# A change to a kernel

A Trainium2 kernel in raw Bass. Each change is traced through the code before it is run; then its result is given, and at the end why.

## The inputs

From the reference program:

~~~python
D_MODEL = 1024
BATCH = 1
SEQ = 512
DEPTH = 1
EPS = 1e-6
POOL_WINDOWS = (2, 4, 8, 16)
POOL_GROUPS = 4
POOL_WIDTH = D_MODEL // 2
POOL_GROUP_DIM = POOL_WIDTH // POOL_GROUPS
DN_HEADS = 8
DN_HEAD_DIM = 128
DN_WIDTH = DN_HEADS * DN_HEAD_DIM
CONV_WIDTH = 4
CHUNK = 64
PEER_HEADS = 8
N_KEYS = 128
N_EXPERTS = N_KEYS * N_KEYS
PEER_TOPK = 16
PEER_HALF = 128
PEER_QUERY_DIM = 2 * PEER_HALF
PEER_BLOCK = 64
SPLIT_POINTS = (
    POOL_WIDTH,
    POOL_WIDTH + 3 * DN_WIDTH,
    POOL_WIDTH + 4 * DN_WIDTH,
    POOL_WIDTH + 4 * DN_WIDTH + DN_HEADS,
    POOL_WIDTH + 4 * DN_WIDTH + 2 * DN_HEADS,
    POOL_WIDTH + 4 * DN_WIDTH + 2 * DN_HEADS + D_MODEL,
)
IN_COLS = POOL_WIDTH + 4 * DN_WIDTH + 2 * DN_HEADS + 2 * D_MODEL
HEAD_DIM = 64
NSA_HEADS = 8
NSA_KV_HEADS = 2
SWA_HEADS = 8
SWA_KV_HEADS = 2
CMP_BLOCK = 32
CMP_STRIDE = 16
CMP_HIDDEN = 256
SLC_BLOCK = 64
N_SELECT = 16
NSA_WINDOW = 512
SWA_WINDOW = 128
Q_BLOCK = 128
RMS_EPS = 1e-6
NEG = -1e30
def setup_inputs(seed=0):
    out = dict(first_inputs(seed))
    for name, value in second_inputs(seed + 1).items():
        if name != "x":
            out[name + "_2"] = value
    return out
def setup_inputs(seed=0):
    import zlib
    import numpy as np
    out = dict(_drawn_inputs(seed))
    spreads = {}
    factors = {'b_ada_2': 4.03, 'g_post_2': 2.67, 'pe_cmp_k_2': 64.0, 'pe_cmp_v_2': 8.0}
    for name, (base, spread) in spreads.items():
        noise = np.random.default_rng([zlib.crc32(name.encode()), seed]).standard_normal(out[name].shape)
        drawn = base * np.exp(spread * noise) if base else spread * noise
        out[name] = __import__('jax').numpy.asarray(drawn.astype(out[name].dtype))
    for name, factor in factors.items():
        out[name] = (out[name] * factor).astype(out[name].dtype)
    return out
~~~

## The kernel

This version passes the check below. Parts that the changes do not touch are left out, as marked.

~~~python
import numpy as np
import concourse.bass as bass
from concourse import mybir
from contextlib import ExitStack
D = 1024
S = 512
P = 128
KT = D // P
TT = S // P
HEADS = 8
HD = 128
TOPK = 16
# ... lines 13 to 29 left out
for _n, _w in (("mix_norm_w", KT), ("conv_w", 96), ("pool_scale", 4), ("a_log", 8), ("dt_bias", 8),
               ("dn_norm_w", 1), ("ffn_norm_w", KT), ("final_norm_w", KT), ("c", KT), ("b_ada", 24),
               ("g_pre", KT), ("g_post", KT), ("sinks", 8), ("pe_k", 16), ("pe_v", 16), ("pool_w", 512),
# ... lines 33 to 36 left out
STREAM = {}
_at = 0
for _n, _w in (("w_in", 52), ("pool_up", 4), ("dn_up", 8), ("mix_out", 8), ("query", 16),
               ("ada", 24), ("experts", 256), ("w_in_2", 37), ("v_tok", 4), ("cmp_k1", 4), ("cmp_v1", 4),
               ("o_nsa", 4), ("o_swa", 4), ("w_out", 8)):
    STREAM[_n] = _at
# ... lines 43 to 46 left out
        self.sem, self.names = sem, names
    def done(self, rnd, name):
        return rnd * len(self.names) + self.names.index(name) + 1
def program(nc, x_in, stream, params_in, consts_in, keys_in, out):
# ... lines 51 to 54 left out
    with ExitStack() as ctx:
        def sb(name, cols, dt=f32):
            return ctx.enter_context(nc.sbuf_tensor(name, [P, cols], dt))
        def sem(name):
            return ctx.enter_context(nc.semaphore(name))
# ... lines 60 to 68 left out
        work = sb("work", 31600)
        ps = ctx.enter_context(nc.psum_tensor("ps", [P, 8, 512], f32))
# ... lines 71 to 73 left out
        def param(name):
            a, w = PARAM[name]
            return params[:, a:a + w]
        ident, ones, upper, iota = (const(n) for n in ("ident", "ones", "upper", "iota"))
        def view(base, at, *dims):
            n = int(np.prod(dims))
            assert at + n <= base.shape[1], (at, dims)
            v = base[:, at:at + n]
            if len(dims) == 1:
                return v
            names = "abcd"[:len(dims)]
            return v.rearrange(f"p ({' '.join(names)}) -> p {' '.join(names)}", **dict(zip(names, dims)))
# ... lines 86 to 90 left out
        XT = view(acts, 0, KT, S)
        XN = view(acts, KT * S, KT, S)
        class Region:
            def __init__(self, base, at=0):
                self.base, self.at = base, at
            def take(self, *dims):
                v = view(self.base, self.at, *dims)
# ... lines 98 to 103 left out
        mod, g_eff = sm.take(24), sm.take(KT)
# ... lines 105 to 108 left out
        r1 = Region(work)
# ... lines 110 to 112 left out
        pool_tmp = Region(work, SIDE - 2 * (16 + S)).take(2, 16 + S)
# ... lines 114 to 124 left out
        slots = [Slot(Region(acts)), Slot(Region(work, SIDE))]
        IN_HI = -(-r1.at // 8) * 8
        r2 = Region(work)
# ... lines 128 to 131 left out
        V1, I1, I1F = r2.take(TT, 16, TOPK), r2.take(TT, 16, TOPK), r2.take(TT, 16, TOPK)
        TOP, POS, PF = r2.take(TT, 8, TOPK), r2.take(TT, 8, TOPK), r2.take(2, TT, 8, TOPK)
        SEL, EQ = r2.take(2, TT, 128), r2.take(2, 2048)
        GSUM = r2.take(TT, 8)
        TR = Region(work, 31600 - 1536)
# ... lines 137 to 142 stand in the diff
            return view(t, 0, *dims)
        UH, UL = split_at("up_hi", work_at, 0, GROUP, 1024), split_at("up_lo", work_at, 4096, GROUP, 1024)
        WH, WL = (split_at("act_hi", work_at, 8192, 2, GROUP, S), split_at("act_lo", work_at, 12288, 2, GROUP, S))
        GG = view(work, 16384, 2, 8, GROUP, BLOCK_T)
        XH, XL = split_at("x_hi", work_at, 20480, KT, S), split_at("x_lo", work_at, 24576, KT, S)
        GE = view(work, 28672, 2, S)
# ... lines 149 to 154 left out
        r5 = Region(work)
        QA, ZZ, GT2, KD = r5.take(8, S), r5.take(8, S), r5.take(16, S), r5.take(3, 2, S)
        at2 = r5.at
        SQ1 = view(work, 0, KT, S)
# ... lines 159 to 165 left out
        VT = Region(work, r5.at + KT * S).take(TT, 384)
        CB, HID = r5.take(2, 16, 62), r5.take(2, 2, 62)
        r6 = Region(work, at2)
        SS, PT = r6.take(3, TT, S), view(acts, KT * S, 2, TT, S)
        w_loaded = [sem(f"w_loaded_{s}") for s in range(RING)]
        tile_done = sem("tile_done")
        bank_free = [sem(f"bank_free_{b}") for b in range(4)]
# ... lines 173 to 198 left out
        sc_done, sc_ready, topk_done, cand_ready = (sem(n) for n in (
            "sc_done", "sc_ready", "topk_done", "cand_ready"))
        cand_used, eq_ready, eq_mul, sel_ready = sem("cand_used"), sem("eq_ready"), sem("eq_mul"), sem("sel_ready")
        i1f_ready = sem("i1f_ready")
# ... lines 203 to 208 stand in the diff
        gelu_done, w_done, y_done, acc_done = sem("gelu_done"), sem("w_done"), sem("y_done"), sem("acc_done")
        x_hi, x_lo, split_hi, split_lo, prod_done = (sem(n) for n in ("x_hi", "x_lo", "split_hi", "split_lo", "prod_done"))
        w_hi = sem("w_hi")
        norm_part, xn_hi, xn_lo = sem("norm_part"), sem("xn_hi"), sem("xn_lo")
# ... lines 213 to 237 left out
        def down_tile(g, e):
            return STREAM["experts"] + (e if g == 0 else 8 * g - 4 + e)
# ... lines 240 to 244 left out
        SPLIT_BEFORE = {STREAM["w_in"]: 0, STREAM["dn_up"]: IN_TILES, STREAM["w_in_2"]: IN_TILES + DN_TILES,
                        STREAM["o_nsa"]: IN_TILES + DN_TILES + IN2_TILES}
# ... lines 247 to 250 left out
        def _(sp):
# ... lines 252 to 255 left out
            with sp.Fori(0, loops) as i:
                for s in range(RING):
                    sp.wait_ge(tile_done, i * RING + (s + 1))
                    sp.dma_start(ring[:, s, :], stream[ds(i * RING + (RING + s), 1), :, :]
                                 .rearrange("o p n -> p (o n)")).then_inc(w_loaded[s], 16)
            for n in range(RING * (loops + 1), N_STREAM):
                sp.wait_ge(tile_done, n - RING + 1)
                sp.dma_start(ring[:, n % RING, :], stream[n, :, :]).then_inc(w_loaded[n % RING], 16)
        @block.gpsimd
        def _(pool):
            g_ = nc.gpsimd
            count = [0]
            def link(ins):
                count[0] += 1
                ins.then_inc(g_chain, 1)
                pool.wait_ge(g_chain, count[0])
# ... lines 272 to 274 left out
            for g in range(4):
                pool.wait_ge(bank_free[g], 1)
                src = XA[:, g, :]
                for x in range(g + 1):
                    dst = pool_tmp[:, x % 2, :]
                    link(g_.tensor_tensor(dst[:, 16:], src[:, 16:], src[:, 16 - 2 ** x:16 + S - 2 ** x], ALU.add))
                    src = dst
                link(g_.tensor_tensor(RS16, src[:, 16:32], first[:, g, :], ALU.mult))
                link(g_.tensor_tensor(RS16, RS16, XA[:, g, 16:32], ALU.subtract))
                link(g_.tensor_scalar(src[:, 16:], src[:, 16:], 1.0 / 2 ** (g + 1), None, ALU.mult))
                link(g_.tensor_tensor(XA[:, g, 16:], src[:, 16:], XA[:, g, 16:], ALU.subtract))
                link(g_.tensor_copy(XA[:, g, 16:32], RS16))
# ... lines 287 to 321 left out
            for d in range(KT):
                pool.wait_ge(bank_free[d % 4], (60 + d) // 4 + 1)
                g_.tensor_tensor(XN[:, d, :], GT[:, d, :], GT[:, 8 + d, :], ALU.add).then_inc(merged, 1)
            for h in range(8):
# ... lines 326 to 331 left out
                g_.tensor_tensor(CAND[:, :, 64:112].rearrange("p c (a b) -> p c a b", a=12),
                                 over(a[:, :, 4:16], 3, 4), over(b[:, :, 0:4], 2, 12), ALU.add).then_inc(cand_ready, 1)
# ... lines 334 to 359 left out
            for m in range(124, 129):
                pool.wait_ge(bank_free[m % 4], m // 4 + 1)
# ... lines 362 to 376 left out
            for d in range(KT):
                pool.wait_ge(bank_free[(137 + d) % 4], (137 + d) // 4 + 1)
                g_.tensor_tensor(XN[:, d, :], GT2[:, d, :], GT2[:, 8 + d, :], ALU.add).then_inc(merged, 1)
            pool.wait_ge(dup_done, 64)
        @block.scalar
        def _(act):
            def link(ins):
                a_count[0] += 1
                ins.then_inc(a_chain, 1)
                act.wait_ge(a_chain, a_count[0])
# ... lines 387 to 389 left out
            def tile_high(n0, t, dst, i=None):
                n, later = n0 + t, 0 if i is None else i
                act.wait_ge(w_loaded[n % RING], later * 16 + 16 * (n // RING + 1))
                if t >= 2:
                    act.wait_ge(tile_done, later * 8 + (n - 1))
                nc.scalar.activation(dst[:, t % 2, :], ring[:, n % RING, :], ACT.Copy).then_inc(tile_hi, 1)
            def x_high(k, src, dst):
                nc.scalar.activation(dst[:, k, :], src[:, k, :], ACT.Copy).then_inc(xn_hi, 1)
# ... lines 398 to 402 left out
            for q in range(4):
                act.dma_start(view(acts, q * 2 * S, 2 * S), x_in[:, q * 2 * S:(q + 1) * 2 * S]).then_inc(x_part[q], 16)
# ... lines 405 to 411 left out
            nc.scalar.activation(ea, param("a_log"), ACT.Exp).then_inc(silu_done, 2)
            nc.scalar.activation(BA_HI, param("w_ba"), ACT.Copy).then_inc(ba_hi, 1)
# ... lines 414 to 418 left out
            for m in range(4):
                act.wait_ge(tile_done, m + 1)
                tile_high(0, m + 2, W_HI1)
                take(m, XA[:, m, 16:], ACT.Copy).then_inc(bank_free[m % 4], 1)
            def raw_of(y, i=None):
                later = 0 if i is None else i * 8
                act.wait_ge(tile_done, later + (y + 5))
                tile_high(0, 6 + y, W_HI1, i)
                act.wait_ge(conv_done, later + (y + 1))
                take(4 + y, RAW[:, y % 2, 3:], ACT.Copy).then_inc(bank_free[y % 4], 1)
# ... lines 429 to 442 left out
            for u in range(8):
                act.wait_ge(tile_done, 29 + u)
                tile_high(0, 30 + u, W_HI1)
                take(28 + u, Z[:, u, :], ACT.Silu).then_inc(bank_free[u % 4], 1)
            act.wait_ge(pool_ready, 1)
            for u in range(16):
                act.wait_ge(tile_done, 37 + u)
                if 38 + u < IN_TILES:
                    tile_high(0, 38 + u, W_HI1)
                take(36 + u, GT[:, u, :], ACT.Sigmoid).then_inc(bank_free[u % 4], 1)
            for g in range(4):
                act.wait_ge(pooly_done, g + 1)
                nc.scalar.activation(XA[:, g, 16:], ps[:, 4 + g, :], ACT.Copy,
                                     scale=param("pool_scale")[:, g:g + 1]).then_inc(yt_ready, 1)
# ... lines 457 to 465 left out
            act.wait_ge(tile_done, 56)
# ... lines 467 to 471 left out
            for r in range(HEADS // 2):
# ... lines 473 to 487 left out
                def ktok(p, h, s, b):
                    act.wait_ge(dT[p].sem, dT[p].done(r, "turn"))
                    nc.scalar.activation(four(s.kt), ps[:, b, :], ACT.Copy).then_inc(dA[p].sem, 1)
# ... lines 491 to 497 left out
                def lts(p, h, s, b):
                    act.wait_ge(dT[p].sem, dT[p].done(r, "lt"))
                    nc.scalar.activation(four(s.df), ps[:, b + 1, :], ACT.Copy).then_inc(dA[p].sem, 1)
# ... lines 501 to 506 left out
                for l in range(1, LEVELS):
                    def x(p, h, s, b):
                        act.wait_ge(dT[p].sem, dT[p].done(r, f"x{l}"))
                        nc.scalar.activation(four(s.x), ps[:, b, :], ACT.Copy).then_inc(dA[p].sem, 1)
                    each(x)
                for c in range(TT):
                    def vn(p, h, s, b):
                        act.wait_ge(dT[p].sem, dT[p].done(r, f"v{c}"))
                        nc.scalar.activation(s.vn, ps[:, b + 1, 0:P], ACT.Copy).then_inc(dA[p].sem, 1)
                    each(vn)
                def osq(p, h, s, b):
# ... lines 518 to 521 left out
                    link(last)
# ... lines 523 to 527 left out
            act.dma_start(view(acts, 0, KT * S), x_in).then_inc(x_loaded, 16)
            z_high(3)
            nd = STREAM["dn_up"]
            for t in range(2):
                tile_high(nd, t, W_HID)
            for t in range(DN_TILES):
                act.wait_ge(tile_done, nd + t + 1)
# ... lines 535 to 539 left out
                else:
                    d = t - KT
                    act.wait_ge(bank_free[d % 4], (68 + d) // 4 + 1)
# ... lines 543 to 545 left out
            for hz in range(17):
                if hz < 16:
                    act.wait_ge(tile_done, STREAM["query"] + hz + 1)
                    take(76 + hz, QP[:, hz, :], ACT.Copy).then_inc(bank_free[hz % 4], 1)
                if hz:
# ... lines 551 to 554 left out
                    nc.scalar.activation(SC[:, q % 2, :, :].rearrange("p c t -> p (c t)"), ps[:, 4 + q % 4, :],
                                         ACT.Copy).then_inc(sc_ready, 1)
            act.wait_ge(gd_ready, 1)
            nc.scalar.activation(TOP.rearrange("p c h k -> p (c h k)"), view(CAND_FLAT, 0, 512), ACT.Exp)\
                .then_inc(ge_ready, 1)
            nc.scalar.activation(zero_exp[:, 0:1], ea[:, 0:1], ACT.Copy).then_inc(gate_out, 4)
            nc.scalar.activation(zero_exp[:, 1:2], ea[:, 0:1], ACT.Copy).then_inc(gate_written[0], 16)
            nc.scalar.activation(zero_exp[:, 2:3], ea[:, 0:1], ACT.Copy).then_inc(gate_written[1], 16)
            for n, dst in enumerate((I1T, I2T, GTT)):
                act.wait_ge(turned, n + 1)
                nc.scalar.activation(dst, ps[:, 4 + n, :], ACT.Copy).then_inc(turned_read, 1)
            nc.scalar.activation(XH.rearrange("p k t -> p (k t)"), view(acts, KT * S, KT * S), ACT.Copy)\
                .then_inc(x_hi, 1)
            with act.Fori(0, S // BLOCK_T // 2) as cc:
                for par in range(2):
                    act.wait_ge(gate_written[par], cc * 16 + 16)
                    with act.Fori(0, BLOCK_T // 16) as j:
                        for q in range(4):
                            act.wait_ge(token_mm, cc * (32 * 4) + j * 16 + (par * 64 + 4 * (q + 1) + 16))
                            nc.scalar.activation(
                                GB[:, par, :, ds(j * 16 + 4 * q, 4)],
                                ps[:, 4 + q, :].rearrange("p (t i) -> p i t", t=4), ACT.Copy)\
                                .then_inc(gate_out, 1)
# ... lines 578 to 583 stand in the diff
                act.wait_ge(w_loaded[n % RING], nth((16 * (n // RING + 1), 32), i))
                if freed is not None:
                    act.wait_ge(tile_done, nth((freed + 1, 16), i))
                nc.scalar.activation(dst, ring[:, n % RING, :], ACT.Copy).then_inc(split_hi, 1)
            def high_down(g, e, i=None):
# ... lines 589 to 594 left out
            def acts_of(g, e, i=None):
                act.wait_ge(tile_done, nth((down_tile(g, e) + 1, 16), i))
# ... lines 597 to 603 left out
                nc.scalar.activation(WH[:, g % 2, e, :], GE[:, e % 2, :], ACT.Copy).then_inc(w_hi, 1)
# ... lines 605 to 613 left out
            for e in range(2):
                high_down(0, e)
            for e in range(GROUP):
                if e < 2:
                    high_down(0, e + 2)
# ... lines 619 to 624 stand in the diff
                for g in range(2, 4):
                    step(g, i - 1)
            step(30)
            for e in range(GROUP):
                high_up(31, e)
# ... lines 630 to 637 left out
            n0 = STREAM["w_in_2"]
# ... lines 639 to 643 left out
            for u in range(16):
                act.wait_ge(tile_done, n0 + u + 1)
                tile_high(n0, u + 2, W_HI2)
                take(92 + u, QA[:, u, :] if u < 8 else ZZ[:, u - 8, :], ACT.Copy if u < 8 else ACT.Silu)\
                    .then_inc(bank_free[u % 4], 1)
            with act.Fori(0, 2) as i:
                for u in range(8):
                    act.wait_ge(tile_done, i * 8 + (n0 + 17 + u))
                    tile_high(n0, 18 + u, W_HI2, i)
                    take(108 + u, GT2[:, ds(i * 8 + u, 1), :].rearrange("p o t -> p (o t)"), ACT.Sigmoid)\
                        .then_inc(bank_free[u % 4], 1)
            for u in range(5):
                act.wait_ge(tile_done, n0 + 33 + u)
                tile_high(n0, 34 + u, W_HI2)
                take(124 + u, KK[:, u, :], ACT.Copy).then_inc(bank_free[u % 4], 1)
            for t in range(39, IN2_TILES):
                tile_high(n0, t, W_HI2)
            act.wait_ge(tile_done, STREAM["v_tok"] + 4)
            for c in range(TT):
                nc.scalar.activation(VT[:, c, :], ps[:, 4 + c, 0:384], ACT.Copy)
                nc.scalar.activation(gn[:, c, :], ps[:, 4 + c, 384:408], ACT.Sigmoid).then_inc(v_ready, 1)
            for kv in range(2):
                act.wait_ge(tile_done, STREAM["cmp_k1" if kv == 0 else "cmp_v1"] + 4)
# ... lines 667 to 670 left out
            nc.scalar.activation(KC[:, 0:62], ps[:, 0, 0:62], ACT.Copy)
            nc.scalar.activation(VC[0:NC_CMP, :, :].rearrange("p g d -> p (g d)"), ps[0:NC_CMP, 1, 0:128], ACT.Copy)\
                .then_inc(kc_ready, 1)
            def exps(u):
# ... lines 675 to 677 left out
                if kind == "swa":
                    nc.scalar.activation(esink[:, par, :], nm[:, par, :], ACT.Exp, bias=param("sinks")[:, h:h + 1])
# ... lines 680 to 685 left out
            def copies(u):
# ... lines 687 to 690 left out
                for x, (kt, tiles) in enumerate(turns(kind)):
# ... lines 692 to 695 left out
                    nc.scalar.activation(PT[0:m, par, kt, a:b], ps[0:m, 4 + chunk % 2, a:b], ACT.Copy)\
# ... lines 697 to 700 left out
            no = STREAM["o_nsa"]
# ... lines 702 to 713 left out
            for t in range(OUT_TILES):
                act.wait_ge(tile_done, no + t + 1)
# ... lines 716 to 721 left out
                if t >= 8:
                    take(145 + t - 8, ZZ[:, t - 8, :], ACT.Copy).then_inc(bank_free[(145 + t - 8) % 4], 1)
                    act.wait_ge(bank_free[(145 + t - 8) % 4], (145 + t - 8) // 4 + 1)
# ... lines 725 to 727 left out
            act.dma_start(out, view(acts, 0, KT * S)).then_inc(out_written, 16)
            act.wait_ge(out_written, 16)
        @block.vector
        def _(dve):
            v = nc.vector
            count = [0]
            def link(ins):
                count[0] += 1
                ins.then_inc(v_chain, 1)
                dve.wait_ge(v_chain, count[0])
# ... lines 738 to 771 left out
            v.tensor_tensor(BA_LO, param("w_ba"), BA_HI.bitcast(f32), ALU.subtract).then_inc(ba_lo, 1)
            for m in range(4):
                tile_low(0, m + 2, W_HI1)
            with dve.Fori(0, 3) as i:
                for u in range(8):
                    tile_low(0, 6 + u, W_HI1, i)
                    raw, y = RAW[:, u % 2, :], CONV[:, u % 2, :]
                    dve.wait_ge(bank_free[u % 4], i * 2 + (u // 4 + 2))
# ... lines 780 to 790 left out
            for d in range(KT):
                dve.wait_ge(tile_done, 53 + d // 2)
                v.tensor_tensor(GT[:, d, :], GT[:, d, :], ps[:, d % 4, :], ALU.mult).then_inc(bank_free[d % 4], 1)
# ... lines 794 to 809 left out
            for r in range(HEADS // 2):
# ... lines 811 to 816 left out
                def bank(b):
# ... lines 818 to 828 left out
                def vb(p, h, s, b):
                    dve.wait_ge(dT[p].sem, dT[p].done(r, "turn"))
                    v.tensor_tensor(s.vb, bank(b + 1), over(beta[:, :, h], 2, HD), ALU.mult).then_inc(dV[p].sem, 1)
                    v.tensor_tensor(s.gu, over(upper, 1, TT), over(g_log[:, :, h], 2, P), ALU.mult)\
                        .then_inc(dV[p].sem, 1)
                def bkk(p, h, s, b):
                    dve.wait_ge(dT[p].sem, dT[p].done(r, "gram"))
                    dve.wait_ge(dG[p].sem, dG[p].done(r, "mask"))
                    v.tensor_tensor(s.lk, bank(b + 2), s.lk, ALU.mult).then_inc(dV[p].sem, 1)
# ... lines 838 to 845 left out
                def upper_kq(p, h, s, b):
                    dve.wait_ge(dG[p].sem, dG[p].done(r, "etm"))
                    v.tensor_tensor(s.et, bank(b + 3), s.et, ALU.mult).then_inc(dV[p].sem, 1)
# ... lines 849 to 852 left out
                def t1(p, h, s, b):
                    dve.wait_ge(dT[p].sem, dT[p].done(r, "t1"))
                    v.tensor_copy(s.t, bank(b)).then_inc(dV[p].sem, 1)
# ... lines 856 to 872 left out
                for c in range(TT):
                    def r_(p, h, s, b):
                        dve.wait_ge(dT[p].sem, dT[p].done(r, f"pq{c}"))
                        v.scalar_tensor_tensor(s.r, ps[:, b, 0:P], nbeg[:, c, h:h + 1], s.vb[:, c, :],
                                               ALU.mult, ALU.add).then_inc(dV[p].sem, 1)
                    def so(p, h, s, b):
# ... lines 879 to 884 left out
                        if c < TT - 1:
                            dve.wait_ge(dV[p].sem, dV[p].done(r, f"s{c - 1}"))
                            v.scalar_tensor_tensor(s.state, s.state, s.egl[:, c:c + 1], ps[:, b + 1, 2 * P:3 * P],
                                                   ALU.mult, ALU.add).then_inc(dV[p].sem, 1)
                        link(v.tensor_scalar(s.t[:, c, :], ps[:, b, P:2 * P], egc[:, c, h:h + 1], None, ALU.mult))
                        v.tensor_tensor(s.t[:, c, :], s.t[:, c, :], o, ALU.add).then_inc(dV[p].sem, 1)
# ... lines 891 to 893 left out
                def dg(p, h, s, b):
                    dve.wait_ge(dA[p].sem, dA[p].done(r, "oroot"))
                    link(v.reciprocal(s.ors, s.ors))
                    v.tensor_tensor(s.lk, over(ident, 1, TT), over(s.ors, 2, P), ALU.mult).then_inc(dV[p].sem, 1)
                def fin(p, h, s, b):
                    dve.wait_ge(dT[p].sem, dT[p].done(r, "turn_o"))
                    v.scalar_tensor_tensor(Z[:, h, :], ps[:, b + 2, :], param("dn_norm_w"), Z[:, h, :],
# ... lines 901 to 903 left out
            nd = STREAM["dn_up"]
# ... lines 905 to 907 left out
            for d in range(KT):
                dve.wait_ge(tile_done, nd + d + 1)
                v.tensor_tensor(GT[:, 8 + d, :], GT[:, 8 + d, :], ps[:, d % 4, :], ALU.mult)\
                    .then_inc(bank_free[d % 4], 1)
# ... lines 912 to 914 left out
            for d in range(KT):
                if d + 10 < DN_TILES:
                    tile_low(nd, d + 10, W_HID)
                dve.wait_ge(tile_done, STREAM["mix_out"] + d + 1)
                v.tensor_tensor(XT[:, d, :], XT[:, d, :], ps[:, d % 4, :], ALU.add).then_inc(bank_free[d % 4], 1)
            for b in range(4):
                dve.wait_ge(bank_free[b], 19)
            norm(1, XT, XN, param("ffn_norm_w")).then_inc(norm_done, 1)
            i1u, posu = I1.bitcast(u32), POS.bitcast(u32)
            def top16(sources, spare, values, indices, sig):
                for c in range(TT):
                    last = v.max(values[c][:, 0:8], sources[c])
                link(last)
# ... lines 928 to 931 left out
                link(last)
                for c in range(TT):
                    last = v.max(values[c][:, 8:16], spare[c])
                link(last)
# ... lines 936 to 954 left out
            for dst, op, n in zip(bits, (ALU.logical_shift_right,) * 2 + (ALU.bitwise_and,) * 2, (4, 2, 12, 3)):
                last = v.tensor_scalar(dst, flat, n, None, op)
            link(last)
            first, second = (PF[:, z, :, :, :].rearrange("p c h k -> p (c h k)") for z in range(2))
            link(v.scalar_tensor_tensor(first, bits[1], 12.0, bits[0], ALU.subtract, ALU.max))
            link(v.scalar_tensor_tensor(second, first, 4.0, bits[2], ALU.is_lt, ALU.mult))
            link(v.tensor_tensor(second, second, bits[3], ALU.add))
            gtmp = view(CAND_FLAT, 0, TT, 8, TOPK)
# ... lines 963 to 972 left out
            for x in range(8):
                if x < 7:
                    eq(x + 1)
                c, z = divmod(x, 2)
# ... lines 977 to 985 stand in the diff
            v.tensor_tensor(TOP, TOP, over(GSUM, 3, TOPK), ALU.mult).then_inc(gate_ready, 1)
            dve.wait_ge(turned_read, 3)
            with dve.Fori(0, S // 16) as j:
                for u in range(0, 16, 4):
# ... lines 990 to 993 left out
            e0 = STREAM["experts"]
# ... lines 995 to 1013 left out
            def accumulate(g, i=None):
                n = e0 + 8 * g + 8 if g < 31 else e0 + 252
                for d in range(KT):
                    if d < KT - 1:
                        dve.wait_ge(y_done, nth((7 * g + d + 1, 14), i))
                    else:
                        dve.wait_ge(tile_done, nth((n + 4, 16), i))
                    dve.wait_ge(acc_done, nth((8 * g + d + 1, 16), i))
                    v.tensor_tensor(XT[:, d, :], XT[:, d, :], ps[:, 2 + d % 4, :], ALU.add).then_inc(acc_done, 1)
# ... lines 1023 to 1033 left out
            v.tensor_tensor(XL, XN, XH.bitcast(f32), ALU.subtract).then_inc(x_lo, 1)
            for e in range(2):
                low_down(0, e)
            for e in range(GROUP):
                if e < 2:
                    low_down(0, e + 2)
# ... lines 1040 to 1045 stand in the diff
            step(30)
            for e in range(GROUP):
                low_up(31, e)
            accumulate(31)
            dve.wait_ge(acc_done, 8 * 32 + 8)
            norm(2, XT, XT, param("final_norm_w"), final_part)
            dve.wait_ge(final_part, KT)
            link(norm(3, XT, XN, g_eff))
            for k in range(KT):
                v.tensor_scalar(XN[:, k, :], XN[:, k, :], mod[:, k:k + 1], None, ALU.add).then_inc(norm_part, 1)
            n0 = STREAM["w_in_2"]
# ... lines 1057 to 1060 left out
            with dve.Fori(0, 4) as i:
# ... lines 1062 to 1066 left out
            dve.wait_ge(tile_done, STREAM["v_tok"] + 4)
            for kv in range(2):
                for m in range(16):
                    last = v.tensor_scalar(CB[:, kv, m, :].rearrange("p (g n) -> p g n", g=2),
                                           XC[:, kv, :, 2 * m:2 * m + 16 * (NC_CMP - 1) + 1:16],
                                           param("pe_k" if kv == 0 else "pe_v")[:, m:m + 1], None, ALU.add)
                last.then_inc(cb_ready, 1)
            def scale(u):
# ... lines 1075 to 1080 left out
                for i in range(TT):
# ... lines 1082 to 1088 left out
                    last = v.scalar_tensor_tensor(SS[:, par, i, 0:w], bias, slope, ps[:, i, 0:w], ALU.mult, ALU.add)
# ... lines 1090 to 1094 left out
                link(last)
                if kind == "swa":
                    link(v.tensor_scalar(mx[:, par, :], mx[:, par, :], NSA_SCALE, param("sinks")[:, h:h + 1],
# ... lines 1098 to 1101 left out
            def factors(u):
# ... lines 1103 to 1105 left out
                if kind == "swa":
                    link(v.tensor_tensor(den[:, par, :], den[:, par, :], esink[:, par, :], ALU.add))
                    v.reciprocal(fac[:, par, :], den[:, par, :]).then_inc(at_fac, 1)
                    return
                link(v.reciprocal(fac[:, par, :], den[:, par, :]))
                b = ("cmp", "slc", "win").index(kind) * 8 + h
                if kind == "cmp":
                    link(v.tensor_tensor(fac[:, par, :], fac[:, par, :], const("seen"), ALU.mult))
# ... lines 1114 to 1121 left out
            no = STREAM["o_nsa"]
# ... lines 1123 to 1140 left out
            for t in range(8):
                dve.wait_ge(tile_done, no + t + 1)
                for d in (2 * t, 2 * t + 1):
                    v.tensor_tensor(GT2[:, d, :], GT2[:, d, :], ps[:, (129 + d) % 4, :], ALU.mult)\
                        .then_inc(bank_free[(129 + d) % 4], 1)
# ... lines 1146 to 1151 left out
            norm(4, ZZ, ZZ, param("g_post")).then_inc(norm_done, 1)
# ... lines 1153 to 1158 left out
        def _(pe):
            def mm(o, lhsT, rhs, start=True, stop=True):
                return nc.tensor.matmul(o, lhsT, rhs, start=start, stop=stop, skip_group_check=True)
            def weights(n):
                pe.wait_ge(w_loaded[n % RING], 16 * (n // RING + 1))
                return ring[:, n % RING, :]
            def project(n, m, x):
                w = weights(n)
                pe.wait_ge(bank_free[m % 4], m // 4)
                for k in range(KT):
                    last = mm(ps[:, m % 4, :], w[:, k * P:(k + 1) * P], x[:, k, :], k == 0, k == KT - 1)
                last.then_inc(tile_done, 1)
# ... lines 1171 to 1174 left out
            def project_split(n0, t, m, j, wh, x, i=None):
                s = (n0 + t) % RING
                pe.wait_ge(tile_lo, nth((SPLIT_BEFORE[n0] + t + 1, 8), i))
                if m >= 4:
                    pe.wait_ge(bank_free[m % 4], m // 4 if i is None else i * 2 + m // 4)
# ... lines 1180 to 1185 left out
                last.then_inc(tile_done, 1)
            def project_half(n, m, x):
                w = weights(n)
                for o in range(2):
                    pe.wait_ge(bank_free[(m + o) % 4], (m + o) // 4)
# ... lines 1191 to 1193 left out
                last.then_inc(tile_done, 1)
            def project_half_split(n0, t, m, k0):
                s = (n0 + t) % RING
                pe.wait_ge(tile_lo, SPLIT_BEFORE[n0] + t + 1)
                for o in range(2):
                    pe.wait_ge(bank_free[(m + o) % 4], (m + o) // 4)
# ... lines 1200 to 1204 left out
                last.then_inc(tile_done, 1)
            def sum_squares(j, sq):
# ... lines 1207 to 1213 left out
                mm(ps[:, 7, :], ones, RS[:, :]).then_inc(norm_bc, 1)
# ... lines 1215 to 1223 left out
            for g in range(4):
                mm(ps[:, 4 + g, :], param("pool_w")[:, g * P:(g + 1) * P], XA[:, g, 16:]).then_inc(pooly_done, 1)
            pe.wait_ge(yt_ready, 4)
            for u in range(4):
                project_half(STREAM["pool_up"] + u, 52 + 2 * u, XA[:, :, 16:])
# ... lines 1229 to 1237 left out
            mm(ps[:, 5, 0:TT * 8], upper, g_log.rearrange("p c h -> p (c h)")).then_inc(gc_done, 1)
            pe.wait_ge(gc_ready, 1)
            for r in range(HEADS // 2):
# ... lines 1241 to 1243 left out
                def sumsq(p, h, s, b):
                    pe.wait_ge(dA[p].sem, dA[p].done(r, "sq"))
                    for x in range(8):
                        last = mm(ps[:, b, x:x + 1], s.sq[:, x // 4, (x % 4) * P:(x % 4 + 1) * P], ones[:, 0:1])
                    last.then_inc(dT[p].sem, 1)
                def spread(p, h, s, b):
                    pe.wait_ge(dV[p].sem, dV[p].done(r, "rd"))
                    mm(ps[:, b, :], ones, s.sq[:, 0, :])
                    mm(ps[:, b + 1, :], ones, s.sq[:, 1, :]).then_inc(dT[p].sem, 1)
                def four(bank, lhsT, rhs=None):
                    for c in range(TT):
                        o = ps[:, bank, c * P:(c + 1) * P]
                        last = mm(o, lhsT(c), rhs(c)) if rhs else nc.tensor.transpose(o, lhsT(c), ident)
# ... lines 1257 to 1265 left out
                def decay(p, h, s, b):
                    pe.wait_ge(dV[p].sem, dV[p].done(r, "gu"))
                    pe.wait_ge(dA[p].sem, dA[p].done(r, "ktok"))
                    mm(ps[:, b, :], ones, s.gu.rearrange("p c t -> p (c t)")).then_inc(dT[p].sem, 1)
# ... lines 1270 to 1278 left out
                for l in range(1, LEVELS):
# ... lines 1280 to 1283 left out
                    def tx(p, h, s, b):
                        pe.wait_ge(dA[p].sem, dA[p].done(r, f"x{l}"))
                        for c in range(TT):
                            if l < LEVELS - 1:
                                mm(ps[:, b + 2, c * 64:(c + 1) * 64], s.tt[:, c, :], pair_side(s.x[:, c, :], l, 0))
                        for c in range(TT):
                            last = mm(ps[:, b + 3, c * 64:(c + 1) * 64], s.x[:, c, :], pair_side(s.tt[:, c, :], l, 1))
# ... lines 1291 to 1293 left out
                for c in range(TT):
                    def pq(p, h, s, b):
                        pe.wait_ge(dV[p].sem, dV[p].done(r, f"o{c - 1}"))
                        mm(ps[:, b, 0:P], QKV[:, 8 + h, c * P:(c + 1) * P], s.state)
                        mm(ps[:, b, P:2 * P], QKV[:, h, c * P:(c + 1) * P], s.state).then_inc(dT[p].sem, 1)
                    def vnew(p, h, s, b):
                        pe.wait_ge(dV[p].sem, dV[p].done(r, f"r{c}" if c else f"u{LEVELS - 1}"))
                        mm(ps[:, b + 1, 0:P], s.tt[:, c, :], s.r if c else s.vb[:, 0, :]).then_inc(dT[p].sem, 1)
                    def outs(p, h, s, b):
                        pe.wait_ge(dA[p].sem, dA[p].done(r, f"vn{c}"))
                        pe.wait_ge(dG[p].sem, dG[p].done(r, "kdec"))
                        last = mm(ps[:, b + 1, P:2 * P], s.et[:, c, :], s.vn)
                        if c < TT - 1:
                            last = mm(ps[:, b + 1, 2 * P:3 * P], s.kt[:, c, :], s.vn)
# ... lines 1308 to 1316 left out
            for u in range(8):
                project_split(STREAM["dn_up"], u, 60 + u, X_DELTA, W_HID, (Z_HI, Z_LO))
            for u in range(8, 16):
                project_split(STREAM["dn_up"], u, 60 + u, X_MERGED, W_HID, (M_HI1, X_LO))
# ... lines 1321 to 1323 left out
            for hz in range(17):
                if hz < 16:
                    project(STREAM["query"] + hz, 76 + hz, XN)
                if hz:
                    q = hz - 1
                    pe.wait_ge(bank_free[(76 + q) % 4], (76 + q) // 4 + 1)
                    if q >= 4:
                        pe.wait_ge(sc_ready, q - 3)
# ... lines 1332 to 1343 stand in the diff
                    last = nc.tensor.transpose(ps[:, bank, c * P:(c + 1) * P], SEL[:, z, c, :], ident)
                last.then_inc(turned, 1)
            pe.wait_ge(gate_ready, 1)
            for c in range(TT):
# ... lines 1348 to 1354 stand in the diff
                        pe.wait_ge(gated_a, j * 4 + (u // 4 + 1))
# ... lines 1356 to 1362 stand in the diff
                    if g or e >= 2:
                        pe.wait_ge(gelu_done, nth((4 * g + e - 1, 8), i))
                    for k in range(KT):
                        ks = slice(k * P, (k + 1) * P)
                        last = three(ps[:, e % 2, :], DH[:, e % 2, ks], DL[:, e % 2, ks], XH[:, k, :], XL[:, k, :],
                                     k == 0, k == KT - 1)
                    last.then_inc(tile_done, 1)
            def expert_out(g, i=None):
                pe.wait_ge(split_lo, nth((8 * g + SPLIT_U[3] + 1 if g < 31 else 256, 16), i))
                pe.wait_ge(w_done, nth((4 * g + 4, 8), i))
                for d in range(KT):
                    pe.wait_ge(acc_done, nth((8 * g + d + 5, 16), i))
                    dd = slice(d * P, (d + 1) * P)
                    for e in range(GROUP):
                        last = three(ps[:, 2 + d % 4, :], UH[:, e, dd], UL[:, e, dd], WH[:, g % 2, e, :],
                                     WL[:, g % 2, e, :], e == 0, e == GROUP - 1)
                        if d == KT - 1:
                            last.then_inc(tile_done, 1)
# ... lines 1381 to 1386 stand in the diff
                    expert_out(g, i)
            hidden(31)
            expert_out(30)
            expert_out(31)
            for j in (2, 3):
                sum_squares(j, XN)
            n0 = STREAM["w_in_2"]
            for t in range(5):
                project_split(n0, t, 92 + t, X_IN2, W_HI2, (X_HI2, X_LO))
            with pe.Fori(0, 4) as i:
                for u in range(8):
                    project_split(n0, 5 + u, 97 + u, X_IN2, W_HI2, (X_HI2, X_LO), i)
            for j in range(4):
                t, n = 37 + j, STREAM["v_tok"] + j
# ... lines 1401 to 1408 left out
                last.then_inc(tile_done, 1)
            for kv in range(2):
                pe.wait_ge(cb_ready, kv + 1)
                pe.wait_ge(v_ready, 4)
                for m in range(16):
                    w = weights(STREAM["cmp_k1" if kv == 0 else "cmp_v1"] + m // 4)
                    for a in range(2):
                        last = mm(ps[:, 4 + 2 * kv + a, 0:62], w[:, (m % 4) * 256 + a * P:(m % 4) * 256 + (a + 1) * P],
                                  CB[:, kv, m, :], m == 0, m == 15)
                    if m % 4 == 3:
                        last.then_inc(tile_done, 1)
            pe.wait_ge(hid_ready, 2)
            for b in range(4):
                pe.wait_ge(bank_free[b], (129 - b + 3) // 4)
            for half in range(2):
                for a in range(2):
                    mm(ps[half * 64:(half + 1) * 64, 0, 0:62], param("w_cmp_k2")[:, a * 64:(a + 1) * 64],
                       HID[:, 0, a, :], a == 0, a == 1)
            for g in range(2):
                for a in range(2):
                    last = mm(ps[0:NC_CMP, 1, g * 64:(g + 1) * 64], HID[:, 1, a, g * NC_CMP:(g + 1) * NC_CMP],
                              param("w_cmp_v2")[:, a * 64:(a + 1) * 64], a == 0, a == 1)
# ... lines 1431 to 1433 left out
            def scores(u):
# ... lines 1435 to 1437 left out
                p0, t = 64 * (h % 2), h // 2 + (4 if kind == "swa" else 0)
                for i in range(TT):
                    q = QA[p0:p0 + 64, t, i * P:(i + 1) * P]
                    w, k0 = key_cols(kind, i)
                    if kind == "cmp":
                        k = KC[p0:p0 + 64, (h // 4) * NC_CMP:(h // 4 + 1) * NC_CMP]
                    else:
                        k = KD[p0:p0 + 64, ("slc", "win", "swa").index(kind), h // 4, k0:k0 + w]
                    last = mm(ps[:, i, 0:w], q, k)
# ... lines 1447 to 1461 left out
            def values(u):
                kind, h = UNITS[u]
                par, p0, t = u % 2, 64 * (h % 2), h // 2 + (4 if kind == "swa" else 0)
# ... lines 1465 to 1467 left out
                o = ps[p0:p0 + 64, 6 + t % 2, :]
                if kind == "cmp":
                    last = mm(o, VC[0:NC_CMP, h // 4, :], PT[0:NC_CMP, par, 0, :], True, False)
                elif kind == "swa":
                    for i in range(TT):
                        for kt in range(max(0, i - 1), i + 1):
                            v = VT[:, kt, 256 + (h // 4) * 64:256 + (h // 4 + 1) * 64]
                            last = mm(o[:, i * P:(i + 1) * P], v, PT[:, par, kt, i * P:(i + 1) * P],
                                      kt == max(0, i - 1), kt == i)
                else:
                    b = 0 if kind == "slc" else 128
                    for kt in range(TT):
                        v = VT[:, kt, b + (h // 4) * 64:b + (h // 4 + 1) * 64]
                        last = mm(o[:, kt * P:], v, PT[:, par, kt, kt * P:], False, kind == "win" and kt == TT - 1)
# ... lines 1482 to 1531 left out
    one = {k: v[0] for k, v in a.items()}
# ... lines 1533 to 1568 left out
    both = np.stack([one["peer_keys_1"], one["peer_keys_2"]], axis=1)
# ... lines 1570 to 1586 left out
~~~

## The check

Each version is built for the chip and then run in the instruction-level simulator with its race detector on. The run must end, and the outputs must be finite and agree with the reference within bounds. A version can fail by a data race, a semaphore race, a deadlock, NaN or inf, wrong values, a read of memory that it has not written, or a refusal by the build. The simulator fills memory that was never written with NaN and refuses most reads of bytes that still belong to an earlier tile. The race detector takes semaphore waits and drains, with what follows from them, as order. Queue order serves between TensorE's matmuls and transposes, except in the row-tile case below; on another engine it does not order a compute instruction's write after an earlier compute instruction's read, whatever the distance. It also counts as data races, when nothing orders them, two engines on one PSUM bank and 32-partition quadrant, reads included; two matmuls from different row tiles of one tiling mode into one bank and quadrant; and two Pool instructions in which different Q7 cores both read or both write the same 16 partitions, the cores being counted from each operand's start partition. A wait on an engine's compute instruction covers its earlier compute instructions. Most reads of SBUF or PSUM bytes last written under another tensor's name are refused, padding included.

## Change 1, to the kernel above

~~~diff
--- before.py
+++ after.py
@@ -137,6 +137,8 @@
         I1T, I2T, GTT = TR.take(S), TR.take(S), TR.take(S)
         r3 = Region(work)
         ONE_A, ONE_B = r3.take(16, P), r3.take(16, P)
+        ADA_PART = (0, 32)
+        ADA_ROWS = view(work, 0, 16 * P)
         GB = r3.take(2, EXPERTS_A, BLOCK_T)
         def split_at(name, base, at, *dims):
             t = nc.alloc_sbuf_tensor_at(name, [P, int(np.prod(dims))], mybir.dt.float32r, offset=base + 4 * at)
@@ -203,6 +205,7 @@
         gd_ready, ge_ready, gate_ready = sem("gd_ready"), sem("ge_ready"), sem("gate_ready")
         turned, turned_read = sem("turned"), sem("turned_read")
         onehot_a, onehot_b, gated_a = sem("onehot_a"), sem("onehot_b"), sem("gated_a")
+        ada_rows, ada_turned = sem("ada_rows"), sem("ada_turned")
         token_mm, gate_out = sem("token_mm"), sem("gate_out")
         gate_written = [sem(f"gate_written_{p}") for p in range(2)]
         gate_loaded = [sem(f"gate_loaded_{p}") for p in range(2)]
@@ -578,6 +581,11 @@
                     act.wait_ge(gate_out, cc * 32 + (16 * (par + 1) + 4))
                     act.dma_start(gate_dram[ds(cc * 2 + par, 1), :, :, :].rearrange("o p i t -> p (o i t)"),
                                   GB[:, par, :, :].rearrange("p i t -> p (i t)")).then_inc(gate_written[par], 16)
+            act.wait_ge(tile_done, STREAM["ada"] + 24)
+            for p0, n in zip(ADA_PART, (16, 8)):
+                last = nc.scalar.activation(ADA_ROWS[p0:p0 + 1, 0:n * P],
+                                            ps[p0:p0 + 1, 0:n // 4, :].rearrange("p b n -> p (b n)"), ACT.Copy)
+            last.then_inc(ada_rows, 1)
             act.wait_ge(x_lo, 1)
             e0 = STREAM["experts"]
             def high(n, dst, freed, i):
@@ -619,6 +627,7 @@
                 acts_of(0, e)
             for e in range(2):
                 high_down(1, e)
+            act.wait_ge(ada_turned, 1)
             step(0)
             step(1)
             with act.Fori(1, 15) as i:
@@ -977,9 +986,6 @@
                 dve.wait_ge(eq_mul, x + 1)
                 v.tensor_reduce(SEL[:, z, c, :], EQ[:, x % 2, :].rearrange("p (n j) -> p n j", j=16),
                                 AX.X, ALU.add).then_inc(sel_ready, 1)
-            dve.wait_ge(tile_done, STREAM["ada"] + 24)
-            link(v.tensor_tensor(mod, ps[:, 3, 0:24], param("b_ada"), ALU.add))
-            link(v.scalar_tensor_tensor(g_eff, mod[:, 8:16], 1.0, param("g_pre"), ALU.add, ALU.mult))
             dve.wait_ge(ge_ready, 1)
             link(v.tensor_reduce(GSUM, TOP, AX.X, ALU.add))
             link(v.reciprocal(GSUM, GSUM))
@@ -1040,6 +1046,11 @@
                 weigh(0, e)
             for e in range(2):
                 low_down(1, e)
+            dve.wait_ge(ada_turned, 1)
+            for bank, a, b in ((6, 0, 16), (7, 16, 24)):
+                last = v.tensor_tensor(mod[:, a:b], ps[:, bank, a:b], param("b_ada")[:, a:b], ALU.add)
+            link(last)
+            link(v.scalar_tensor_tensor(g_eff, mod[:, 8:16], 1.0, param("g_pre"), ALU.add, ALU.mult))
             with dve.Fori(0, 15) as i:
                 for g in range(2):
                     step(g, i)
@@ -1332,12 +1343,6 @@
                     for c in range(TT):
                         last = mm(ps[:, 4 + q % 4, c * P:(c + 1) * P], QP[:, q, c * P:(c + 1) * P], keys[:, q, :])
                     last.then_inc(sc_done, 1)
-            pe.wait_ge(bank_free[3], 23)
-            for u in range(24):
-                w = weights(STREAM["ada"] + u)
-                for k in range(KT):
-                    last = mm(ps[:, 3, u:u + 1], w[:, k * P:(k + 1) * P], param("c")[:, k:k + 1], k == 0, k == KT - 1)
-                last.then_inc(tile_done, 1)
             for z, bank in ((0, 4), (1, 5)):
                 for c in range(TT):
                     pe.wait_ge(sel_ready, 8)
@@ -1348,7 +1353,7 @@
                 last = nc.tensor.transpose(ps[:, 6, c * P:(c + 1) * P], TOP[:, c, :, :].rearrange("p h k -> p (h k)"), ident)
             last.then_inc(turned, 1)
             pe.wait_ge(turned_read, 3)
-            with pe.Fori(0, S // 16) as j:
+            def gate_tokens(j):
                 for u in range(16):
                     if u % 4 == 0:
                         pe.wait_ge(gate_out, j * 4 + (u // 4 + 1))
@@ -1356,7 +1361,18 @@
                         pe.wait_ge(onehot_b, j * 4 + (u // 4 + 1))
                     mm(ps[:, 4 + u // 4, (u % 4) * P:(u % 4 + 1) * P], ONE_B[:, u, :], ONE_A[:, u, :])\
                         .then_inc(token_mm, 1)
-            pe.wait_ge(x_lo, 1)
+            for b in range(4):
+                pe.wait_ge(bank_free[b], 23)
+            for t in range(24):
+                w = weights(STREAM["ada"] + t)
+                p0 = ADA_PART[t // 16]
+                for k in range(KT):
+                    last = mm(ps[p0:p0 + 1, t // 4 % 4, (t % 4) * P:(t % 4 + 1) * P], param("c")[:, k:k + 1],
+                              w[:, k * P:(k + 1) * P], k == 0, k == KT - 1)
+                last.then_inc(tile_done, 1)
+                gate_tokens(t)
+            with pe.Fori(24, S // 16) as j:
+                gate_tokens(j)
             def hidden(g, i=None):
                 for e in range(GROUP):
                     pe.wait_ge(split_lo, nth((8 * (g - 1) + SPLIT_D[e] + 1 if g else e + 1, 16), i))
@@ -1381,6 +1397,11 @@
                     if d < KT - 1:
                         last.then_inc(y_done, 1)
             hidden(0)
+            pe.wait_ge(ada_rows, 1)
+            for t in range(24):
+                p0 = ADA_PART[t // 16]
+                last = mm(ps[:, 6 + t // 16, t:t + 1], ADA_ROWS[p0:p0 + 1, (t % 16) * P:(t % 16 + 1) * P], ones[p0:p0 + 1, 0:1])
+            last.then_inc(ada_turned, 1)
             with pe.Fori(0, 15) as i:
                 for g in range(2):
                     hidden(g + 1, i)
~~~

### Trace

1. Hunks in order.
- New `ADA_PART = (0, 32)`; `ADA_ROWS`, a view of `work` columns 0..2047, the columns of `ONE_A`.
- New semaphores `ada_rows`, `ada_turned`.
- ScalarE, after the gate loop: waits `tile_done`, copies PSUM partition 0 banks 0..3 and partition 32 banks 0..1 into `ADA_ROWS`, increments `ada_rows`.
- ScalarE: `wait_ge(ada_turned, 1)` before `step(0)`.
- VectorE: the early `mod`/`g_eff` block and its `tile_done` wait go.
- VectorE: `mod` is read from banks 6 and 7 after `ada_turned`.
- TensorE: the ada matmuls into bank 3 go, with `wait_ge(bank_free[3], 23)`.
- TensorE: the token loop body becomes `gate_tokens(j)`.
- TensorE: ada matmuls with swapped operands into banks 0..3, interleaved with `gate_tokens(t)`; `pe.wait_ge(x_lo, 1)` is removed.
- TensorE: 24 turning matmuls into banks 6 and 7 after `hidden(0)`.

2. Ada matmuls. The stationary operand is `param("c")[:, k:k + 1]` (K=128, M=1), the moving one is 128 columns of `w`, and the output is one partition by 128 fp32. t=0: partition 0, bank 0, columns 0..127. t=15: partition 0, bank 3, columns 384..511. t=16: partition 32, bank 0. t=23: partition 32, bank 1, columns 384..511. Output starts 0 and 32 are legal column tiles. Each group of eight k finishes before the next starts, and per the Trainium skill, "PSUM — Partial Sum Buffer", a later first matmul clears written-bits and leaves data, so finished groups keep their sums. Are banks 0..3 free? The last users are projections 88..91; projection 88 is the 23rd use of bank 0 (88//4+1), likewise 89..91 for banks 1..3, so `wait_ge(bank_free[b], 23)` covers ScalarE's `take`.

3. Token loop and `tile_done`. `S // 16` is 32: `gate_tokens(0..23)` unrolled, then `Fori(24, 32)`. Waits are `j * 4 + (u // 4 + 1)`: 1 for j=0, u=0; 97 for j=24; 128 for j=31, u=12, the same sequence as before. `STREAM["ada"]` = 52+4+8+8+16 = 88; `tile_done` rises from 88 to 112 over the 24 tiles, matching ScalarE's wait for 112. TensorE consumes stream tiles in unchanged order, and the loader's refills of the ring wait only on `tile_done`, so `weights(88 + t)` cannot close a cycle with the token loop.

4. ScalarE copy into `ADA_ROWS`. First copy: partition 0, 2048 columns from banks 0..3. Second: partition 32, 1024 columns from banks 0..1; both ranges were written in step 2. Is `ONE_A` still in use? ScalarE's last gate wait is cc=3, j=3, par=1, q=3 if `BLOCK_T` is 64: 384+48+64+16+16 = 528. `token_mm` gets 512 increments from 32×16 matmuls; the constant 16 is an offset whose source is left out, which gives 528. That wait covers the last matmul reading `ONE_A`, and that matmul waited on the one-hot producers through the waits in `gate_tokens`. `ADA_ROWS` is read under the name `work`, the name it is written under.

5. Does `hidden(0)` overwrite banks 0 and 1 while ScalarE copies them? `hidden(0)` starts with `wait_ge(split_lo, e + 1)`. ScalarE's `high` instructions come after the copies on its queue and increment `split_hi`; a wait on an engine's compute instruction covers its earlier compute instructions. The body of `low_down` is left out; its instruction subtracts the high part and so needs `split_hi`. On that chain the copies precede `hidden(0)`.

6. The removed `pe.wait_ge(x_lo, 1)`. `hidden(0)` reads `XH` and `XL`. On VectorE the `XL` subtraction precedes `low_down(0, e)`, which increments `split_lo`, so TensorE's wait on `split_lo` covers `XL`. ScalarE also keeps `act.wait_ge(x_lo, 1)` ahead of `high`, and the `XH` copy is earlier on that same queue.

7. Aliasing of `ADA_ROWS` with `UH`. `UH` is `split_at("up_hi", work_at, 0, GROUP, 1024)`, the same bytes under another name. If ScalarE wrote `UH` between the copy and TensorE's read, the read would be refused. The printed ScalarE prologue holds `high_down`, `acts_of(0, e)` and `high_down(1, e)`, then `wait_ge(ada_turned, 1)`, then `step(0)`. `acts_of` writes `WH` (offset 8192 on) and uses `GE` (28672 on). `high_up` appears in print only after `step(30)`, and its place inside `step` is left out; `step(0)` lies behind the `ada_turned` wait. `UL` begins at 4096, past column 2047. Deadlock: `ada_turned` needs `hidden(0)` and `ada_rows`; `hidden(0)` needs `split_lo` up to 4 and `gelu_done` up to 2, all produced before the new waits of ScalarE and VectorE.

8. Turning matmuls. t=0: `ADA_ROWS[0:1, 0:128]` (K=1, M=128) by `ones[0:1, 0:1]`, output bank 6 column 0 on 128 partitions. t=15: bank 6 column 15. t=16: `ADA_ROWS[32:33, 0:128]` by `ones[32:33, 0:1]`, bank 7 column 16. t=23: columns 896..1023, bank 7 column 23. Both operands start on the same partition, as the row tile position demands. Do two row tiles meet in one bank? Row tile 0 writes only bank 6, row tile 32 only bank 7. Earlier writers of these banks are the K=128 gate matmuls; ScalarE's reads of banks 6 and 7 precede the copy that increments `ada_rows`, so `wait_ge(ada_rows, 1)` orders both.

9. Does one increment cover both row tiles? `last.then_inc(ada_turned, 1)` sits on t=23, row tile 32. The Trainium skill, "TensorE: Matmul & The Clock Gate", states matmuls start and end in program order, so an increment on the last tile is sound, and the check lets a wait on a compute instruction cover the engine's earlier compute instructions. VectorE's read of bank 6 and ScalarE's later `UH` write both follow that wait.

10. VectorE reads. `ps[:, 6, 0:16]` and `ps[:, 7, 16:24]` are exactly the written columns; one PSUM input each. The two adds write disjoint parts of `mod`; `link(last)` precedes the `g_eff` read of `mod[:, 8:16]`. Column t holds c·w_t over partitions, the value the old code put in `ps[:, 3, u]`. Apart from the `g_eff` read of `mod[:, 8:16]`, `mod` and `g_eff` are first read after `accumulate(31)`. Who writes banks 6 and 7 next? `hidden` uses 0..1, `expert_out` 2..5; `sum_squares(2, XN)` reaches bank 7 after `expert_out(31)`, which waits on `acc_done` from VectorE instructions later than these reads. Meanwhile ScalarE's printed PSUM work in this phase does not name banks 6 or 7; what `acts_of` reads is left out, while `hidden` fills banks 0 and 1.

11. Removed VectorE wait on `tile_done` 112. Following it are `wait_ge(ge_ready, 1)` and gate work that touches no ada data. The transposes into banks 4 and 5 lose `bank_free[3]`; they keep `sel_ready` 8, which follows the top-k work on the scores that ScalarE copied from banks 4..7. `expert_out(0)` writes banks 2 and 3 after `ada_rows` has been waited on.

12. Weighing. No printed line shows an unordered access, an unmet count or an illegal operand. The riskiest new accesses are `hidden(0)` writing banks 0 and 1 after ScalarE's copy, closed by `pe.wait_ge(split_lo, ...)` through `split_hi`, and the reuse of `UH` bytes, closed by `act.wait_ge(ada_turned, 1)`. Both chains pass through bodies left out, which leaves a race as the residual risk. The version should pass.

Verdict before the run: it passes the check (chance of passing: 72 in 100).

### Result

The version passed the check.

## Why change 1 passed

A near version failed with a data race:

~~~text
PsumBankConflict: PSUM bank conflict (core 0): PE WRITE(ps) and the earlier PE WRITE(ps) both use PSUM bank 6, partitions 0-31, and nothing orders them: the earlier instruction is PE instruction #3843 and engine PE is only synchronized with PE instructions through #3779. PSUM collision: two Tensor Engine matmuls from different row tiles (stationary operands at SBUF partitions 0 and 32, tiling mode 32x128) write the same PSUM bank quadrant (partitions 0-127 and 0-127) without ordering. The PE array runs different row tiles of one tiling mode concurrently; on trn2 this is NRT error 1004 (PSUM_COLLISION) at 4 or more fp32 columns per matmul and silently wrong sums at 1-2 columns.
[cut]
~~~

From that version to this one:

~~~diff
--- before.py
+++ after.py
@@ -1048,5 +1048,7 @@
                 low_down(1, e)
             dve.wait_ge(ada_turned, 1)
-            link(v.tensor_tensor(mod, ps[:, 6, 0:24], param("b_ada"), ALU.add))
+            for bank, a, b in ((6, 0, 16), (7, 16, 24)):
+                last = v.tensor_tensor(mod[:, a:b], ps[:, bank, a:b], param("b_ada")[:, a:b], ALU.add)
+            link(last)
             link(v.scalar_tensor_tensor(g_eff, mod[:, 8:16], 1.0, param("g_pre"), ALU.add, ALU.mult))
             with dve.Fori(0, 15) as i:
@@ -1399,5 +1401,5 @@
             for t in range(24):
                 p0 = ADA_PART[t // 16]
-                last = mm(ps[:, 6, t:t + 1], ADA_ROWS[p0:p0 + 1, (t % 16) * P:(t % 16 + 1) * P], ones[p0:p0 + 1, 0:1])
+                last = mm(ps[:, 6 + t // 16, t:t + 1], ADA_ROWS[p0:p0 + 1, (t % 16) * P:(t % 16 + 1) * P], ones[p0:p0 + 1, 0:1])
             last.then_inc(ada_turned, 1)
             with pe.Fori(0, 15) as i:
~~~

The weakest place is the set of 24 turning matmuls. Their stationary operand `ADA_ROWS[p0:p0 + 1, ...]` starts at partition 0 for t = 0..15 and at partition 32 for t = 16..23, so they run in two row tiles, and each writes 128 output partitions.

The rule comes from the check, the message and the Trainium skill, "PSUM — Partial Sum Buffer": two TensorE writes from different row tiles of one tiling mode into one bank and quadrant collide unless software orders them, and queue order does not.

The near version wrote all 24 columns to `ps[:, 6, t:t + 1]`. Its message names two PE writes in bank 6, partitions 0-31, with stationary operands at SBUF partitions 0 and 32, the two values of `ADA_PART`; #3843 is likely one of t = 0..15. With one column per matmul, the message gives silently wrong sums as the effect on trn2 (not run).

Here `ps[:, 6 + t // 16, t:t + 1]` sends row tile 0 to bank 6 and row tile 32 to bank 7, so no bank holds both. VectorE follows with `((6, 0, 16), (7, 16, 24))`, exactly the written columns, behind `dve.wait_ge(ada_turned, 1)`.

The trace in hindsight. Step 8 decided it: row tile 0 writes only bank 6 and row tile 32 only bank 7, the separation the near version lacked. Step 4 rested on an assumed `BLOCK_T` of 64 and an unprinted offset of 16 on `token_mm`. Steps 5 and 6 rested on the left-out body of `low_down`, step 7 on the bodies of `step`, `high_down` and `acts_of`, step 10 on `acts_of` and `sum_squares`, step 11 on left-out top-k waits. The pass settles, for the race detector, the doubts of step 12: `hidden(0)` against ScalarE's copies of banks 0 and 1, and the reuse of the `UH` bytes.

To carry over. When a change adds matmuls with a short contraction whose operands start at different SBUF partitions (here 0 and 32), list the PSUM bank and quadrant each row tile writes. Row tiles of one tiling mode need separate banks or quadrants, or a wait or an explicit drain between them, even for disjoint columns, and the readers must follow the same bank map.
